# A change to a kernel

A Trainium2 kernel in raw Bass. Each change is traced through the code before it is run; then its result is given, and at the end why.

## The inputs

From the reference program:

~~~python
D_MODEL = 1024
BATCH = 1
SEQ = 1024
DEPTH = 1
DEC_BATCH = 8
DEC_SEQ = 8
PAST_LEN = 256
PAGE_SIZE = 128
HEAD_DIM = 64
N_HEADS = D_MODEL // HEAD_DIM
H_A = (3 * N_HEADS) // 8
G_B = N_HEADS // 4
H_C = N_HEADS - H_A - G_B
W_A = H_A * HEAD_DIM
W_B = G_B * HEAD_DIM
W_C = H_C * HEAD_DIM
MIX_WIDTH = W_A + W_B + W_C
GDN_CONV = 4
GDN_CHUNK = 64
CHUNK = 128
FOX_QBLOCK = 128
D_FF = 2816
FFN_CONV = 3
N_IN = 4 * W_A + 2 * H_A + 2 * W_B + 3 * W_C + H_C
EPS = 1e-6
NEG_INF = -1e30
kernel_name = 'hymba_gdn_gmlp_fox_convffn_step'
~~~

The reference program's inputs, by name, type and shape:

~~~text
x_prompt: float32 [1, 1024, 1024]
x_sample: float32 [8, 8, 1024]
state_gdn_conv: float32 [1, 8, 3, 1152]
state_gdn_S: float32 [1, 8, 6, 64, 64]
cache_fox_k: float32 [1, 20, 128, 6, 64]
cache_fox_v: float32 [1, 20, 128, 6, 64]
cache_fox_logf: float32 [1, 20, 128, 6]
state_ffn_conv: float32 [1, 8, 2, 5632]
page_table: int32 [8, 2]
c_prompt: float32 [1, 1024]
c_sample: float32 [8, 1024]
w_ada: float32 [1, 1024, 6144]
b_ada: float32 [1, 6144]
g_pre_mix: float32 [1, 1024]
g_post_mix: float32 [1, 1024]
g_pre_ffn: float32 [1, 1024]
g_post_ffn: float32 [1, 1024]
w_in: float32 [1, 1024, 3218]
w_out: float32 [1, 1024, 1024]
gdn_conv_w: float32 [1, 4, 1152]
gdn_A_log: float32 [1, 6]
gdn_dt_bias: float32 [1, 6]
gdn_norm_g: float32 [1, 64]
chunk_ln_g: float32 [1, 256]
chunk_ln_b: float32 [1, 256]
chunk_w_s: float32 [1, 4, 128, 128]
chunk_b_s: float32 [1, 4, 128]
fox_f_bias: float32 [1, 6]
w_up: float32 [1, 1024, 5632]
ffn_conv_w: float32 [1, 3, 5632]
w_down: float32 [1, 2816, 1024]
~~~

## The kernel

This version passes the check below. Parts that the changes do not touch are left out, as marked.

~~~python
from contextlib import ExitStack
import concourse.bass as bass
import numpy as np
from concourse import mybir
F32 = mybir.dt.float32
BF16 = mybir.dt.bfloat16
F32R = mybir.dt.float32r
I32 = mybir.dt.int32
ACT = mybir.ActivationFunctionType
ALU = mybir.AluOpType
AX = mybir.AxisListType
P = 128
D = 1024
KD = D // P
SEQ = 1024
NT = SEQ // P
NBATCH = 8
SSEQ = 8
NSAMP = NBATCH * SSEQ
TOK = SEQ + NSAMP
# ... lines 21 to 29 left out
KF = D_FF // P
# ... lines 31 to 43 left out
C_ID = 0
# ... lines 45 to 123 left out
    def __init__(self, eng, sem, base=0):
        self.eng, self.sem, self.base, self.n = eng, sem, base, 0
    def link(self, ins, K=None):
# ... lines 127 to 135 left out
    for sem, n in waits:
# ... lines 137 to 146 left out
    def sem(name, ahead=0):
        taken.append(nc.alloc_semaphore(name=name))
        if ahead:
            nc.sync.sem_inc(taken[-1], ahead)
        return taken[-1]
    return sem
def flat(ap):
    return ap.rearrange("p a n -> p (a n)")
class Kernel:
    pass
def modulation(nc, ctx, K):
    with ExitStack() as own:
        sem = stage_semaphores(nc, own)
        sb = lambda n, s, d=F32: own.enter_context(nc.sbuf_tensor(n, s, d))
# ... lines 161 to 167 left out
        ps = [own.enter_context(nc.psum_tensor(f"mod_ps{i}", [P, 512], F32)) for i in range(2)]
# ... lines 169 to 227 left out
        def _(act):
            act.wait_ge(c_in, 16)
            act.activation(csT[:], cT[:], ACT.Silu).then_inc(c_silu, 1)
            def evict(g, k, first):
# ... lines 232 to 235 left out
                act.activation(mr[:, k], ps[k][0:NSEQ, :], ACT.Copy).then_inc(mod_out, 1)
# ... lines 237 to 242 left out
        def _(dve):
# ... lines 244 to 249 left out
            for n, (shift, scale) in enumerate(((0, 1), (3, 4))):
                dve.scalar_tensor_tensor(
                    K.gain[:, n], modT[:, scale * KD:(scale + 1) * KD, :], 1.0,
                    K.gpre[:, n, :].unsqueeze(2).broadcast_to([P, KD, NSEQ]), ALU.add, ALU.mult).then_inc(g_done, 1)
# ... lines 254 to 273 left out
def token_projection(nc, ctx, K):
    with ExitStack() as own:
        sem = stage_semaphores(nc, own)
        sb = lambda n, s, d=F32: own.enter_context(nc.sbuf_tensor(n, s, d))
        xt = K.xt
        junk = sb("tp_junk", [P, D])
        hs = sb("tp_hs", [P, 2, KD, P])
        uv = sb("tp_uv", [P, 2, 2 * W_B])
        ss = sb("tp_ss", [P, 2, 4])
# ... lines 283 to 297 left out
        x_in = K.x_in
        small_in = sem("tp_small_in")
        sumsq, ms_set, r_set, xn_set, x_turned = sem("sumsq"), sem("ms_set"), sem("r_set"), sem("xn_set"), sem("x_turned")
# ... lines 301 to 305 left out
        half_set, ws_set, v_out, cv_out = sem("half_set"), sem("ws_set"), sem("v_out"), sem("cv_out")
# ... lines 307 to 311 left out
        def _(sp):
            def load(t, k, rows=P):
                sp.dma_start(xt[0:rows, k], K.x[bass.ds(t * P, rows)]).then_inc(x_in[k], 16)
# ... lines 315 to 318 left out
            def step(t, k, rows, nxt):
# ... lines 320 to 327 left out
                sp.dma_start(K.scr_tok[bass.ds(t * P, rows)], tok[0:rows, k]).then_inc(tok_out[k], 16)
# ... lines 329 to 353 left out
        def _(pool):
            pool.memset(mhalf[:], -0.5).then_inc(half_set, 1)
            pool.wait_ge(half_set, 1)
# ... lines 357 to 362 left out
            def stage(t, k, rows):
                wait_apart(pool, K, (sumsq, t + 1))
                pool.tensor_scalar(ss[0:rows, k, 1:2], ss[0:rows, k, 0:1], 1.0 / D, EPS, ALU.mult, ALU.add).then_inc(ms_set, 1)
                pool.wait_ge(ms_set, t + 1)
                pool.tensor_tensor(ss[0:rows, k, 2:3], ss[0:rows, k, 1:2], mhalf[0:rows], ALU.pow).then_inc(r_set, 1)
            def copy_h(t, k, rows):
                pool.wait_ge(h_set, t + 1)
                pool.tensor_copy(K.hT[:, :, bass.ds(t * P, rows)], hs[:, k, :, 0:rows]).then_inc(h_copied, 1)
            def step(t, k, rows, nxt):
# ... lines 372 to 376 left out
                pool.tensor_scalar(mv[0:rows, 2:3], mv[0:rows, 1:2], EPS, None, ALU.add).then_inc(ln_v, 1)
# ... lines 378 to 382 left out
        def _(act):
            def stage(t, k, rows):
                act.wait_ge(x_in[k], 8 * (t - k) + 16)
                act.activation(junk[0:rows], xt[0:rows, k], ACT.Square, accum_out=ss[0:rows, k, 0:1]).then_inc(sumsq, 1)
                act.wait_ge(r_set, t + 1)
                act.activation(xt[0:rows, k], xt[0:rows, k], ACT.Copy, scale=ss[0:rows, k, 2:3]).then_inc(xn_set, 1)
            def step(t, k, rows, nxt):
# ... lines 390 to 399 left out
                act.activation(v_of(t, rows), psV[0:rows, 0:W_C].rearrange("p (j b d) -> p j b d", j=PAIRS, b=2),
                               ACT.Copy).then_inc(vc_set, 1)
            tiles(act, stage, step)
        @block.vector
        def _(dve):
# ... lines 405 to 419 left out
            def step(t, k, rows, nxt):
# ... lines 421 to 436 left out
                dve.tensor_tensor(v, v, lnb[0:rows], ALU.add).then_inc(vln_set, 1)
# ... lines 438 to 445 left out
        def _(pe):
# ... lines 447 to 453 left out
            def gemm(t, ps, k, rows, part, sem_):
# ... lines 455 to 481 left out
def feature_projection(nc, ctx, K):
    with ExitStack() as own:
        sem = stage_semaphores(nc, own)
        sb = lambda n, s, d=F32: own.enter_context(nc.sbuf_tensor(n, s, d))
        RING = 4
# ... lines 487 to 503 left out
        ps = [own.enter_context(nc.psum_tensor(f"fp_ps{i}", [P, 3, 512], F32)) for i in range(2)]
# ... lines 505 to 512 left out
        sq_set, n_mm, r_set = sem("fp_sq_set"), sem("fp_n_mm"), sem("fp_r_set")
# ... lines 514 to 522 left out
        def _(sp):
# ... lines 524 to 528 left out
            for i in range(FT):
# ... lines 530 to 538 left out
                if 0 <= a < FT_A:
                    sp.wait_ge(silu_set, a + 1)
                    sp.dma_start(K.scr_qkv[:, a], yb[:, a % 3]).then_inc(q_out[a % 3], 16)
                    if a < NQK:
                        sp.wait_ge(r_set, 3 * a + 3)
# ... lines 544 to 557 left out
        def _(pe):
            def norm(a, p):
                c, w = PIECES[p]
                if p < 2:
                    pe.wait_ge(sq_set, a + 1)
                    after(pe, r_set, 3 * a)
                else:
                    pe.wait_ge(r_set, 3 * a + 1)
# ... lines 566 to 572 left out
            for i in range(FT):
# ... lines 574 to 576 left out
                for kk in range(KD):
# ... lines 578 to 587 left out
                    if 0 <= t <= NT and kk == 1:
                        if t == 0:
                            pe.wait_ge(row_dve, 10)
                            pe.wait_ge(row_in, 32)
                            pe.wait_ge(r_set, 3 * NQK)
# ... lines 593 to 619 left out
        def _(act):
            act.wait_ge(zero_set, 3)
            def evict(i):
# ... lines 623 to 627 left out
                act.activation(zs[:, k, :, TAPS_A - 1:], ps[1 - k][:, 2, 0:NSAMP].rearrange("p (b s) -> p b s", s=SSEQ),
                               ACT.Copy).then_inc(fm_out, 1)
            def silu(i):
                act.wait_ge(conv_set, i + 1)
                act.activation(yb[:, i % 3], yb[:, i % 3], ACT.Silu).then_inc(silu_set, 1)
                if i < NQK:
                    act.wait_ge(silu_set, i + 1)
                    after(act, n_mm, 3 * (i - 1))
                    act.activation(sq[:, i % 2], yb[:, i % 3], ACT.Square).then_inc(sq_set, 1)
# ... lines 637 to 655 left out
            for c in range(FT_C):
# ... lines 657 to 664 left out
                act.activation(K.qkc[:, c, SEQ:TOK], ps[i % 2][:, 2, 0:NSAMP], ACT.Copy, scale=scale).then_inc(fm_out, 1)
# ... lines 666 to 670 left out
        def _(dve):
# ... lines 672 to 694 left out
            def norm(a):
                after(dve, r_out[a % 2], 16 * (a // 2))
                for p, (c, w) in enumerate(PIECES):
                    dve.wait_ge(n_mm, 3 * a + p + 1)
                    dve.tensor_scalar(rb[:, a % 2, c:c + w], N_BANK[p][0:2, 0:w], EPS, float(HD) if a < PAIRS else 1.0, ALU.add, ALU.mult)\
                        .then_inc(r_set, 1)
# ... lines 701 to 729 left out
def forgetting_attention(nc, ctx, K):
    with ExitStack() as own:
        sem = stage_semaphores(nc, own)
        sb = lambda n, s, d=F32: own.enter_context(nc.sbuf_tensor(n, s, d))
# ... lines 734 to 744 left out
        c16_set, s_mm, at_chain, max_set, p_set, t_mm, pt_act, pt_dve, pv_mm, dg_set, o_act, o_dve = (
            sem("fa_" + n) for n in "c16_set s_mm at_chain max_set p_set t_mm pt_act pt_dve pv_mm dg_set o_act o_dve".split())
# ... lines 747 to 763 left out
        def spread(eng, n):
# ... lines 765 to 772 left out
            else:
                eng.activation(dst, src, ACT.Copy).then_inc(pt_act, 1)
        def output(eng, q, hh):
# ... lines 776 to 780 left out
            else:
                eng.activation(dst, src, ACT.Copy).then_inc(o_act, 1)
# ... lines 783 to 840 left out
        def _(act):
            def exp(u, hh):
# ... lines 843 to 845 left out
                act.activation(p, p, ACT.Exp, bias=st[:, u % 2, hh, 1:2], accum_out=st[:, u % 2, hh, 2:3]).then_inc(p_set, 1)
# ... lines 847 to 858 left out
        def _(dve):
            dve.tensor_copy(c16[:], K.cst[:, C_ID:C_ID + 2 * P]).then_inc(c16_set, 1)
# ... lines 861 to 875 left out
            def scale(u, hh):
                dve.wait_ge(p_set, 2 * u + hh + 1)
                chain.link(dve.reciprocal(st[:, u % 2, hh, 3:4], st[:, u % 2, hh, 2:3]))
                dve.tensor_scalar(dg[:, u % 2, hh, :], K.ident, st[:, u % 2, hh, 3:4], None, ALU.mult).then_inc(dg_set, 1)
# ... lines 880 to 891 left out
def cached_attention(nc, ctx, K):
    with ExitStack() as own:
        sem = stage_semaphores(nc, own)
        sb = lambda n, s, d=F32: own.enter_context(nc.sbuf_tensor(n, s, d))
# ... lines 896 to 915 left out
        clear, clear_d, q_set, d_set, ca_exp, ca_norm, ca_chain = (
            sem("ca_" + n) for n in "clear clear_d q_set d_set exp norm chain".split())
        ca_s, ca_p, ca_t, ca_pt, ca_v, ca_om, ca_o, ca_out = (
            sem("ca_" + n, 1) for n in "s p t pt v om o out".split())
        block = own.enter_context(nc.Block())
        @block.sync
        def _(sp):
            sp.dma_start(table[:], K.page_table).then_inc(table_in, 16)
            sp.wait_ge(table_in, 16)
            def load(b, k):
                after(sp, ca_v, b)
                for pg in range(NPAGE):
                    v = sp.value_load(table[0:1, bass.ds(b * NPAGE + pg, 1)], min_val=0, max_val=NPOOL - 1)
                    rows = slice(pg * PAGE, (pg + 1) * PAGE)
                    sp.dma_start(kp[:, k, :, rows], K.ckT[bass.ds(v, 1)].rearrange("a p j n -> (a p) j n")).then_inc(page_in[k], 16)
                    sp.dma_start(vp[:, k, pg, :], K.cv[bass.ds(v, 1)].rearrange("a p n -> (a p) n")).then_inc(page_in[k], 16)
                    sp.dma_start(lf[:, k, rows], K.clf[bass.ds(v, 1)].rearrange("a p n -> (a p) n")).then_inc(page_in[k], 16)
# ... lines 933 to 939 left out
        def _(pool):
# ... lines 941 to 943 left out
            def stage(b, k):
# ... lines 945 to 954 left out
                pool.tensor_copy(mk[:, k, PAST:KEYS], K.cst[0:R, bass.ds(b * NSAMP + C_CAUS, NSAMP)]).then_inc(q_set, 1)
# ... lines 956 to 1000 left out
        def _(act):
            with act.Fori(0, NBATCH // 2) as i:
                for k in range(2):
                    b = 2 * i + k
                    act.wait_ge(ca_p, b + 2)
                    act.activation(pb[:, k], pb[:, k], ACT.Exp, bias=st[:, k, 1:2], accum_out=st[:, k, 2:3]).then_inc(ca_exp, 1)
                for k in range(2):
# ... lines 1008 to 1011 left out
                    act.activation(pt[0:NSAMP, k, NPAGE, :], psT[k][0:NSAMP, NPAGE * R:3 * R], ACT.Copy).then_inc(ca_pt, 1)
# ... lines 1013 to 1047 left out
def delta_rule(nc, ctx, K):
    with ExitStack() as own:
        sem = stage_semaphores(nc, own)
        sb = lambda n, s, d=F32: own.enter_context(nc.sbuf_tensor(n, s, d))
# ... lines 1052 to 1081 left out
        ss = sb("dr_ss", [P, 3, H])
# ... lines 1083 to 1089 left out
        Q = {(0, 0): bank[0], (1, 0): bank[1], (0, 1): bank[2], (1, 1): bank[3]}
        bank_k, bank_v = bank[4], bank[5]
        A, B = bank[0:2], bank[2:4]
        C = bank[4:8]
        (dc_in, s0_in, init, m16_set, kv_mm, kv_out, e_mm, e_set, g_mm, la_set, sub_chain, sub_set, bt_init) = (
            sem("dr_" + n) for n in "dc_in s0_in init m16_set kv_mm kv_out e_mm e_set g_mm la_set sub_chain sub_set bt_init".split())
        (ex_set, ex0_set, x_mm, x_set, y_mm, t_set, tt_set, tt6_set, kq_mm, r_set, r_chain, oq_set, vn_mm, vn_set, s_mm, o_mm,
         s2_set, s_set, osb_set, sq_set, red_set, rn_chain, rn_set, oo_set, og_set, ot_mm, h_set) = (
            sem("dr_" + n) for n in ("ex_set ex0_set x_mm x_set y_mm t_set tt_set tt6_set kq_mm r_set r_chain oq_set vn_mm vn_set s_mm "
                                     "o_mm s2_set s_set osb_set sq_set red_set rn_chain rn_set oo_set og_set ot_mm h_set").split())
        sk_mm, sk_set, pick_set, st_mm, s0_scaled, s0_set, s_out = (
            sem("dr_" + n) for n in "sk_mm sk_set pick_set st_mm s0_scaled s0_set s_out".split())
        g_in, la_out, la_in = ([sem(f"dr_{n}{k}") for k in range(3)] for n in ("g_in", "la_out", "la_in"))
# ... lines 1103 to 1128 left out
        def _(sp):
            sp.dma_start(dc[:], K.dcst_d).then_inc(dc_in, 16)
            def load(i):
                n, c0 = SIZE[i], START[i]
                after(sp, g_mm, 4 * (i - 2))
                sp.dma_start(stg[:, i % 3, :, 0:n], K.scr_qkv[:, :, c0:c0 + n]).then_inc(g_in[i % 3], 16)
# ... lines 1135 to 1161 left out
            def again(i):
# ... lines 1163 to 1170 left out
                sp.dma_start(stg[:, i % 3, 0:2 * PAIRS, 0:n], K.scr_qkv[:, 0:2 * PAIRS, c0:c0 + n]).then_inc(g_in[i % 3], 16)
# ... lines 1172 to 1215 left out
        def _(pool):
# ... lines 1217 to 1247 left out
            def norm(i):
                n = SIZE[i]
                pool.wait_ge(red_set, i + 1)
                pool.tensor_scalar(ss[0:n, 1], ss[0:n, 0], 1.0 / HD, EPS, ALU.mult, ALU.add).then_inc(rn_chain, 1)
                pool.wait_ge(rn_chain, i + 1)
                pool.tensor_tensor(ss[0:n, 2], ss[0:n, 1], mhalf[0:n], ALU.pow).then_inc(rn_set, 1)
            def gate(i):
# ... lines 1255 to 1257 left out
                pool.tensor_tensor(flat(oo[0:n]), flat(oo[0:n]), tok[0:n, i % 2, 0:W_A], ALU.mult).then_inc(og_set, 1)
# ... lines 1259 to 1283 left out
        def _(pe):
            def turn_kv(i):
                n = SIZE[i]
                pe.wait_ge(g_in[i % 3], 16 * (i // 3 + 1))
# ... lines 1288 to 1292 left out
            def decays(i):
                n, c0 = SIZE[i], START[i]
                mask = mk16 if n == P else mk8
                for b, (e, x, nh) in enumerate(BANK):
                    after(pe, la_set, 4 * (i - 1) + b + 1)
                    ps = Q[e, x]
# ... lines 1299 to 1368 left out
            def state_products(i):
                n = SIZE[i]
                pe.wait_ge(g_in[i % 3], 16 * ((NP + i) // 3 + 1))
# ... lines 1372 to 1382 left out
            def new_values(i):
                n = SIZE[i]
                ps = C[2] if i else C[3]
                pe.wait_ge(r_set, i + 1)
# ... lines 1387 to 1396 left out
            def outputs(i):
                n = SIZE[i]
                ps = C[2] if i else C[3]
# ... lines 1400 to 1422 left out
            def sample_states():
                pe.wait_ge(s0_in, 16)
                pe.wait_ge(kv_out, 2 * NP)
                pe.wait_ge(g_in[0], 16 * 4)
# ... lines 1427 to 1488 left out
        def _(act):
# ... lines 1490 to 1520 left out
            def values(i):
# ... lines 1522 to 1526 left out
                act.activation(flat(vn[0:n]), (C[2] if i else C[3])[0:n, 0:W_A], ACT.Copy).then_inc(vn_set, 1)
            def square(i):
# ... lines 1529 to 1531 left out
                act.activation(sq[0:n], osb[0:n], ACT.Square).then_inc(sq_set, 1)
            def mixed(i):
                n, c0 = SIZE[i], START[i]
                act.wait_ge(ot_mm, i + 1)
                act.activation(K.hT[:, 0:3, c0:c0 + n], C[0][:, 0:3 * n].rearrange("p (j c) -> p j c", j=3), ACT.Copy).then_inc(h_set, 1)
                act.activation(K.hT[:, 3:5, c0:c0 + n], C[1][:, 0:2 * n].rearrange("p (j c) -> p j c", j=2), ACT.Copy).then_inc(h_set, 1)
# ... lines 1538 to 1569 left out
        def _(dve):
# ... lines 1571 to 1589 left out
            def t_of(i, l, g):
# ... lines 1591 to 1593 left out
                dve.tensor_tensor(T[:, i % 2, g::2], T[:, i % 2, g::2], a, ALU.subtract).then_inc(t_set, 1)
                dve.wait_ge(y_mm, 10 * p + 4 * l + 2 * g + 2)
                dve.tensor_tensor(TT[:, i % 2, g::2], TT[:, i % 2, g::2], b, ALU.subtract).then_inc(tt_set, 1)
            def residual(i):
# ... lines 1598 to 1600 left out
                if i:
                    for e in range(2):
                        ps = C[e][:, 0:192].rearrange("p (h d) -> p h d", h=G3)
# ... lines 1604 to 1608 left out
                dve.tensor_tensor(R[0:n], bv[0:n, i], R1[0:n], ALU.subtract).then_inc(r_set, 1)
                if i:
                    for e in range(2):
                        ps = C[e][:, 192:384].rearrange("p (h d) -> p h d", h=G3)
# ... lines 1613 to 1616 left out
            def scaled(i):
# ... lines 1618 to 1620 left out
                dve.tensor_tensor(oo[0:n], osb[0:n], by_head(ss[0:n, 2], n), ALU.mult).then_inc(oo_set, 1)
            def out(i):
# ... lines 1623 to 1627 left out
                dve.tensor_tensor(flat(osb[0:n]), flat(oq[0:n]), (C[2] if i else C[3])[0:n, 0:W_A], ALU.add).then_inc(osb_set, 1)
            def state(i):
                dve.wait_ge(s_mm, i)
                dve.wait_ge(s2_set, i)
                dve.tensor_tensor(S[:], S2[:], C[3][:, 0:PAIRS * HD].rearrange("p (j v) -> p j v", j=PAIRS), ALU.add).then_inc(s_set, 1)
            def sums(i):
                n = SIZE[i]
                dve.wait_ge(sq_set, i + 1)
                after(dve, rn_set, i)
                dve.tensor_reduce(ss[0:n, 0], sq[0:n], AX.X, ALU.add).then_inc(red_set, 1)
# ... lines 1638 to 1650 left out
            for j in range(PAIRS):
                dve.wait_ge(st_mm, 2 * j + 2)
                dve.wait_ge(s0_scaled, j + 1)
                dve.tensor_tensor(S0[:, j], S0[:, j], C[j][:].rearrange("p (b v) -> p b v", b=NBATCH), ALU.add).then_inc(s0_set, 1)
# ... lines 1655 to 1670 left out
def output_projection(nc, ctx, K):
    with ExitStack() as own:
        sem = stage_semaphores(nc, own)
        sb = lambda n, s, d=F32: own.enter_context(nc.sbuf_tensor(n, s, d))
# ... lines 1675 to 1678 left out
        x1 = sb("op_x1", [P, 2, D])
        xn = sb("op_xn", [P, 2, D])
        junk = sb("op_junk", [P, D])
        ss = sb("op_ss", [P, 2, 8])
        mhalf = sb("op_mhalf", [P, 1])
        gg = sb("op_gg", [P, 2, D])
# ... lines 1685 to 1688 left out
        (g_in, staged, mm, sq_set, r_chain, r_set, x1_chain, x1_set, sq1_set, r1_set, xn_set, turned, h2_set, h2_chain,
         gg_set, half_set, hi_set, lo_set) = (sem("op_" + n) for n in (
             "g_in staged mm sq_set r_chain r_set x1_chain x1_set sq1_set r1_set xn_set turned h2_set h2_chain gg_set "
             "half_set hi_set lo_set").split())
        x_in = [sem("op_x_in0"), sem("op_x_in1")]
# ... lines 1694 to 1704 left out
        def _(sp):
            for kk in range(KD):
                sp.dma_start(wo[:, kk], K.w_out_d[:, kk]).then_inc(w_in[kk], 16)
            sp.dma_start(gp[:], K.gpost_d[0:1].broadcast_to([P, D])).then_inc(g_in, 16)
            sp.dma_start(gg[:, 0], K.scr[0:1, 2 * D:3 * D].broadcast_to([P, D])).then_inc(g_in, 16)
            for b in range(NBATCH):
                sp.dma_start(gg[b * SSEQ:(b + 1) * SSEQ, 1], K.scr[b + 1:b + 2, 2 * D:3 * D].broadcast_to([SSEQ, D]))\
                    .then_inc(g_in, 16)
            def step(t, k, rows):
                after(sp, x1_set, t - 1)
                sp.dma_start(xt[0:rows, k], K.x[bass.ds(t * P, rows)]).then_inc(x_in[k], 16)
            tiles(sp, step)
        @block.gpsimd
        def _(pool):
            pool.memset(mhalf[:], -0.5).then_inc(half_set, 1)
            pool.wait_ge(half_set, 1)
            def stage(t, k, rows):
                after(pool, mm, t - 1)
                pool.tensor_copy(ms[:, k, :, 0:rows], K.hT[:, :, bass.ds(t * P, rows)]).then_inc(staged, 1)
            def step(t, k, rows):
                for i, (ready, out) in enumerate(((sq_set, r_set), (sq1_set, r1_set))):
                    c = 4 * i
                    wait_apart(pool, K, (ready, t + 1))
                    pool.tensor_scalar(ss[0:rows, k, c + 1:c + 2], ss[0:rows, k, c:c + 1], 1.0 / D, EPS, ALU.mult, ALU.add)\
                        .then_inc(r_chain, 1)
                    pool.wait_ge(r_chain, 2 * t + i + 1)
                    pool.tensor_tensor(ss[0:rows, k, c + 2:c + 3], ss[0:rows, k, c + 1:c + 2], mhalf[0:rows], ALU.pow)\
                        .then_inc(out, 1)
            def lo(t, rows):
                pool.wait_ge(hi_set, t + 1)
                pool.tensor_tensor(K.h_lo[:, :, bass.ds(t * P, rows)], h_of[rows][:, :, 0:rows],
                                   K.h_hi[:, :, bass.ds(t * P, rows)], ALU.subtract).then_inc(lo_set, 1)
# ... lines 1737 to 1757 left out
        def _(pe):
            def gemm(t, k, rows):
# ... lines 1760 to 1767 left out
                last.then_inc(mm, 1)
# ... lines 1769 to 1785 left out
        def _(act):
            def step(t, k, rows):
                act.wait_ge(mm, t + 1)
                act.activation(junk[0:rows], psO[k][0:rows, :], ACT.Square, accum_out=ss[0:rows, k, 0:1]).then_inc(sq_set, 1)
                act.wait_ge(x1_set, t + 1)
                act.activation(junk[0:rows], x1[0:rows, k], ACT.Square, accum_out=ss[0:rows, k, 4:5]).then_inc(sq1_set, 1)
                act.dma_start(K.scr_x[bass.ds(t * P, rows)], x1[0:rows, k]).then_inc(x1_out[k], 16)
                act.wait_ge(r1_set, t + 1)
                after(act, turned, t - 1)
                act.activation(xn[0:rows, k], x1[0:rows, k], ACT.Copy, scale=ss[0:rows, k, 6:7]).then_inc(xn_set, 1)
            def hi(t, rows):
                act.wait_ge(h2_set, t + 1)
                act.activation(K.h_hi[:, :, bass.ds(t * P, rows)], h_of[rows][:, :, 0:rows], ACT.Copy).then_inc(hi_set, 1)
# ... lines 1799 to 1811 left out
        def _(dve):
            dve.wait_ge(g_in, 16 * (2 + NBATCH))
            dve.tensor_tensor(gg[:, 0], gg[:, 0], gp[:], ALU.mult)
            dve.tensor_tensor(gg[0:NSAMP, 1], gg[0:NSAMP, 1], gp[0:NSAMP], ALU.mult).then_inc(gg_set, 1)
            dve.wait_ge(gg_set, 1)
            def residual(t, k, rows):
                dve.wait_ge(r_set, t + 1)
# ... lines 1819 to 1825 left out
                dve.wait_ge(x_in[k], 8 * (t - k) + 16)
                dve.tensor_tensor(x1[0:rows, k], x1[0:rows, k], xt[0:rows, k], ALU.add).then_inc(x1_set, 1)
# ... lines 1828 to 1851 left out
def ffn_up(nc, ctx, K, yT):
    with ExitStack() as own:
        sem = stage_semaphores(nc, own)
        sb = lambda n, s, d=F32: own.enter_context(nc.sbuf_tensor(n, s, d))
        RING = 2
        NTILE = 2 * KF
        wu = sb("fu_w", [P, RING, KD, P])
        w_hi = sb("fu_whi", [P, RING, KD, P], F32R)
        w_lo = sb("fu_wlo", [P, RING, KD, P], F32R)
# ... lines 1861 to 1866 left out
        ps = [own.enter_context(nc.psum_tensor(f"fu_ps{i}", [P, 3, 512], F32)) for i in range(2)]
        w_in = [sem(f"fu_w_in{k}") for k in range(RING)]
        w_hi_set, w_lo_set, small_in, mm, out, halo, chain_s, gelu_set, y_set, zero_set, st_out = (sem("fu_" + n) for n in (
# ... lines 1870 to 1879 left out
        def _(sp):
# ... lines 1881 to 1884 left out
            with sp.Fori(1, NTILE // RING) as i:
                for k in range(RING):
                    sp.wait_ge(w_lo_set, RING * (i - 1) + k + 1)
                    sp.dma_start(wu[:, k], K.w_up_d[bass.ds(RING * i + k, 1)].rearrange("a p k n -> (a p) k n"))\
# ... lines 1889 to 1894 left out
        def _(pe):
            def tile(i, slot):
                pe.wait_ge(w_hi_set, i + 1)
                after(pe, out, i - 1)
                for kk in range(KD):
                    for h in (K.h_hi, K.h_lo):
                        for n, (c, size) in enumerate(COLS):
                            pe.matmul(ps[slot][:, n, 0:size], w_hi[:, slot, kk, :], h[:, kk, c:c + size],
                                      start=(kk == 0 and h is K.h_hi), stop=False)
                pe.wait_ge(w_lo_set, i + 1)
                for kk in range(KD):
                    for n, (c, size) in enumerate(COLS):
                        last = pe.matmul(ps[slot][:, n, 0:size], w_lo[:, slot, kk, :], K.h_hi[:, kk, c:c + size],
                                         start=False, stop=(kk == KD - 1))
                last.then_inc(mm, 1)
            pairs(pe, tile)
        @block.gpsimd
        def _(pool):
            for k in range(2):
                pool.memset(zp[:, k, 0:TAPS_F - 1], 0.0).then_inc(zero_set, 1)
            def split(i, k):
                pool.wait_ge(w_hi_set, i + 1)
                after(pool, mm, i - 1)
                pool.tensor_tensor(w_lo[:, k], wu[:, k], w_hi[:, k], ALU.subtract).then_inc(w_lo_set, 1)
            def tile(i, k):
                after(pool, conv_set, i)
                pool.tensor_copy(zs[:, k, :, 0:TAPS_F - 1], prev[:, bass.ds(i, 1)].rearrange("p a b n -> p (a b) n"))\
# ... lines 1922 to 1924 left out
                pool.tensor_copy(flat(pst[:, bass.ds(i, 1)]), zp[:, k, SEQ:SEQ + TAPS_F - 1]).then_inc(copied, 1)
                pool.tensor_copy(prev[:, bass.ds(i, 1)].rearrange("p a b n -> p (a b) n"), zs[:, k, :, SSEQ:])\
                    .then_inc(copied, 1)
            split(0, 0)
            split(1, 1)
            pool.wait_ge(small_in, 32)
            tile(0, 0)
            with pool.Fori(1, KF) as i:
                split(2 * i, 0)
                tile(2 * i - 1, 1)
                split(2 * i + 1, 1)
# ... lines 1936 to 1938 left out
        def _(act):
            act.wait_ge(zero_set, 2)
            def split(i, k):
                act.wait_ge(w_in[k], 8 * (i - k) + 16)
                after(act, mm, i - 1)
                act.activation(w_hi[:, k], wu[:, k], ACT.Copy).then_inc(w_hi_set, 1)
            def evict(i, k):
                act.wait_ge(mm, i + 1)
                after(act, conv_set, i)
                after(act, copied, 2 * i - 1)
                act.activation(zp[:, k, TAPS_F - 1:TAPS_F - 1 + 2 * THIRD].rearrange("p (a n) -> p a n", a=2),
                               ps[k][:, 0:2, 0:THIRD], ACT.Copy)
                act.activation(zp[:, k, TAPS_F - 1 + 2 * THIRD:], ps[k][:, 2, 0:REST], ACT.Copy)
                act.activation(zs[:, k, :, TAPS_F - 1:], ps[k][:, 2, REST:REST + NSAMP].rearrange("p (b s) -> p b s", s=SSEQ),
                               ACT.Copy).then_inc(out, 1)
            def gelu(j):
                act.wait_ge(conv_set, 2 * j + 2)
                act.activation(flat(yT[:, bass.ds(j, 1)]), flat(yT[:, bass.ds(j, 1)]), ACT.Gelu_apprx_tanh).then_inc(gelu_set, 1)
            split(0, 0)
            split(1, 1)
            evict(0, 0)
            with act.Fori(1, KF) as j:
                split(2 * j, 0)
                evict(2 * j - 1, 1)
                gelu(j - 1)
                split(2 * j + 1, 1)
# ... lines 1965 to 1968 left out
        def _(dve):
            dve.wait_ge(small_in, 32)
            def conv(j, k):
                i = 2 * j + k
                chain = Chain(dve, chain_s, i * 4)
                y = yT[:, bass.ds(j, 1)] if k == 0 else cb[:].unsqueeze(1)
                yp = flat(y[:, :, 0:SEQ])
                ys = y[:, :, SEQ:TOK].rearrange("p a (b s) -> p (a b) s", s=SSEQ)
                dve.wait_ge(out, i + 1)
                dve.wait_ge(halo, i + 1)
                for tap in range(TAPS_F):
                    w = flat(cw[:, bass.ds(i, 1), tap:tap + 1])
                    a, b = zp[:, k, tap:tap + SEQ], zs[:, k, :, tap:tap + SSEQ]
                    if tap == 0:
                        one = dve.tensor_scalar(yp, a, w, None, ALU.mult)
                        two = dve.tensor_scalar(ys, b, w, None, ALU.mult)
                    else:
                        one = dve.scalar_tensor_tensor(yp, a, w, yp, ALU.mult, ALU.add)
                        two = dve.scalar_tensor_tensor(ys, b, w, ys, ALU.mult, ALU.add)
                    if tap < TAPS_F - 1:
                        one.then_inc(chain_s, 1)
                        chain.n += 1
                        chain.link(two)
                two.then_inc(conv_set, 1)
            def pair(j):
                conv(j, 0)
                conv(j, 1)
                dve.wait_ge(conv_set, 2 * j + 3)
                dve.wait_ge(gelu_set, j + 1)
                y = flat(yT[:, bass.ds(j, 1)])
                dve.tensor_tensor(y, y, cb[:], ALU.mult).then_inc(y_set, 1)
            pair(0)
            with dve.Fori(1, KF) as j:
                pair(j)
def ffn_down(nc, ctx, K, yT):
    with ExitStack() as own:
        sem = stage_semaphores(nc, own)
        sb = lambda n, s, d=F32: own.enter_context(nc.sbuf_tensor(n, s, d))
        RING = 2
        NPASS, TP = 3, 3
        W = TP * P
        wd = sb("fd_w", [P, RING, D])
        w_hi = sb("fd_whi", [P, RING, D], F32R)
        w_lo = sb("fd_wlo", [P, RING, D], F32R)
        y_hi = sb("fd_yhi", [P, RING, W], F32R)
        y_lo = sb("fd_ylo", [P, RING, W], F32R)
        x1 = sb("fd_x1", [P, TP, D])
        yo = sb("fd_yo", [P, TP, D])
        junk = sb("fd_junk", [P, D])
        ss = sb("fd_ss", [P, TP, 4])
# ... lines 2019 to 2033 stand in the diff
                after(sp, lo_set, g - RING + 1)
                sp.dma_start(wd[:, k], K.w_down_d[bass.ds(f, 1)].rearrange("a p n -> (a p) n")).then_inc(w_in[k], 16)
            load(0, 0, 0)
            load(1, 1, 1)
            sp.dma_start(gp[:], K.gpost_d[1:2].broadcast_to([P, D])).then_inc(g_in, 16)
            sp.dma_start(gg[:, 0], K.scr[0:1, 5 * D:6 * D].broadcast_to([P, D])).then_inc(g_in, 16)
            for b in range(NBATCH):
                sp.dma_start(gg[b * SSEQ:(b + 1) * SSEQ, 1], K.scr[b + 1:b + 2, 5 * D:6 * D].broadcast_to([SSEQ, D]))\
                    .then_inc(g_in, 16)
            for p in range(NPASS):
                with sp.Fori(1, KF // 2) as i:
                    for k in range(2):
                        load(2 * i + k, k, 2 * i + k + KF * p)
                if p + 1 < NPASS:
                    for k in range(2):
                        load(k, k, k + KF * (p + 1))
# ... lines 2050 to 2056 stand in the diff
                part(1, 1, 1 + KF * p, p)
                if late and p:
                    late(p - 1)
                with eng.Fori(1, KF // 2) as i:
                    for k in range(2):
                        part(2 * i + k, k, 2 * i + k + KF * p, p)
                if p + 1 < NPASS:
                    part(0, 0, KF * (p + 1), p + 1)
                for n, rows in enumerate(width(p)[1]):
                    finish(p, n, rows)
            if late:
                late(NPASS - 1)
        @block.gpsimd
        def _(pool):
# ... lines 2071 to 2079 stand in the diff
                pool.tensor_scalar(ss[0:rows, k, 1:2], ss[0:rows, k, 0:1], 1.0 / D, EPS, ALU.mult, ALU.add)\
                    .then_inc(r_chain, 1)
                pool.wait_ge(r_chain, t + 1)
                pool.tensor_tensor(ss[0:rows, k, 2:3], ss[0:rows, k, 1:2], mhalf[0:rows], ALU.pow).then_inc(r_set, 1)
# ... lines 2084 to 2098 stand in the diff
            for p in range(NPASS):
                slice_of(p, 0, KF * p, first=True)
                slice_of(p, 1, KF * p + 1)
                with pe.Fori(1, KF // 2 - 1) as i:
                    for k in range(2):
                        slice_of(p, k, 2 * i + k + KF * p)
# ... lines 2105 to 2113 stand in the diff
                act.wait_ge(w_in[k], 8 * (g - k) + 16)
                after(act, mm, g - 1)
# ... lines 2116 to 2128 stand in the diff
                    store(act, TP * p + n)
            slices(act, part, finish, late)
            for n in range(TP):
                act.wait_ge(y_out[n], 16 * NPASS)
# ... lines 2133 to 2142 stand in the diff
                t = TP * p + n
                if t == 0:
                    dve.wait_ge(g_in, 16 * (2 + NBATCH))
                    dve.tensor_tensor(gg[:, 0], gg[:, 0], gp[:], ALU.mult)
                    dve.tensor_tensor(gg[0:NSAMP, 1], gg[0:NSAMP, 1], gp[0:NSAMP], ALU.mult).then_inc(gg_set, 1)
# ... lines 2148 to 2160 stand in the diff
    with ExitStack() as ctx:
        sb = lambda stack, n, s, d=F32, side="left": stack.enter_context(nc.sbuf_tensor(n, s, d, side=side))
        sem = lambda n: ctx.enter_context(nc.semaphore(n))
        K.x, K.cT, K.w_ada, K.b_ada, K.cst_d, K.gpre_d = A["x"], A["cT"], A["w_ada"], A["b_ada"], A["cst"], A["gpre"]
        K.dcst_d = A["dcst"]
        K.w_tm_d, K.gn_d, K.lng_d, K.lnb_d, K.wsT_d, K.wsT8_d, K.bs_d = (A[n] for n in "w_tm gn lng lnb wsT wsT8 bs".split())
        K.w_fm_d, K.gprev_d, K.gconv_d, K.bias_d, K.reset_d = (A[n] for n in "w_fm gprev gconv bias reset".split())
        K.page_table, K.ckT, K.cv, K.clf, K.s0_d = (A[n] for n in "page_table ckT cv clf s0".split())
        K.w_out_d, K.gpost_d, K.w_up_d, K.fprev_d, K.fconv_d, K.w_down_d = (
            A[n] for n in "w_out gpost w_up fprev fconv w_down".split())
        K.y, K.v_out, K.chunk_v, K.p_gconv, K.s_gconv, K.k_out, K.logf_out, K.p_S, K.s_S, K.p_fconv, K.s_fconv = (
            O[n] for n in "y v chunk_v p_gconv s_gconv k logf p_S s_S p_fconv s_fconv".split())
        K.scr = nc.dram_tensor("scr_mod", (NSEQ, 6 * D), F32).ap()
        K.scr_x = nc.dram_tensor("scr_x1", (TOK, D), F32).ap()
        K.scr_tok = nc.dram_tensor("scr_tok", (TOK, W_A + W_B), F32).ap()
        K.scr_qkv = nc.dram_tensor("scr_qkv", (P, FT_A, TOK), F32).ap()
        scr_la = nc.dram_tensor("scr_la", (NT + 1, 2, H_A * (P * P + P)), F32).ap()
        K.la_at = lambda i, n, a: head_squares(scr_la[i, a], n)
        K.la_blocks = lambda i, n: diagonal_blocks(scr_la[i, 1], n)
        K.scr_T = nc.dram_tensor("scr_T", (2, NT + 1, 8 * H_A, 256), F32).ap()
        K.scr_nd = nc.dram_tensor("scr_nd", (H_C, SEQ), F32).ap()
        K.cst_in, K.x_in, K.w_tm_in = sem("cst_in"), [sem("x_in0"), sem("x_in1")], [sem(f"w_tm_in{k}") for k in range(3)]
        K.scr_out = [sem("scr_out0"), sem("scr_out1")]
        with ExitStack() as mixer, ExitStack() as up:
            K.cst = sb(mixer, "cst", [P, C_END], side="right")
            K.gpre = sb(mixer, "gpre", [P, 2, KD], side="right")
            K.gain = sb(mixer, "gain", [P, 2, KD, NSEQ], side="right")
            K.shift = sb(mixer, "shift", [P, 2, KD, NSEQ], side="right")
            K.hT = sb(mixer, "hT", [P, KD, TOK], side="right")
            K.ident, K.tri = K.cst[:, C_ID:C_ID + P], K.cst[:, C_TRI:C_TRI + P]
            K.tri8 = K.cst[0:NSAMP, C_TRI8:C_TRI8 + NSAMP]
            with ExitStack() as mix:
                K.rows = sb(mix, "rows", [P, TOK])
                K.tm = sb(mix, "tm", [P, NT + 1, 5 * H_A])
                K.ec = sb(mix, "ec", [P, NT + 1, 3 * H_A])
                K.gl = sb(mix, "gl", [P, PAIRS, 16])
                with ExitStack() as group_c:
# ... lines 2198 to 2204 left out
                    K.qkc = sb(group_c, "qkc", [P, FT_C, TOK])
# ... lines 2206 to 2210 left out
            K.h_hi, K.h_lo = (sb(up, n, [P, KD, TOK], F32R) for n in ("h_hi", "h_lo"))
            output_projection(nc, ctx, K)
            mixer.close()
            with ExitStack() as ffn:
                yT = sb(ffn, "yT", [P, KF, TOK], side="right")
                ffn_up(nc, ctx, K, yT)
                up.close()
                ffn_down(nc, ctx, K, yT)
# ... lines 2219 to 2223 left out
    rows = ap[0:H_A * (n // 16) * step].rearrange("(q x) -> q x", x=step)[:, 0:16 * n]
    return rows.rearrange("q (r y) -> q r y", r=16)[:, :, 0:16]
OUTS = {
    "y": (TOK, D), "v": (TOK, W_C), "chunk_v": (NSAMP, W_B), "p_gconv": (P, FT_A, TAPS_A - 1),
    "s_gconv": (P, FT_A, NBATCH, TAPS_A - 1), "k": (P, PAIRS, TOK), "logf": (H_C, TOK), "p_S": (P, PAIRS, HD),
    "s_S": (P, PAIRS, NBATCH, HD), "p_fconv": (P, 2 * KF, TAPS_F - 1), "s_fconv": (P, 2 * KF, NBATCH, TAPS_F - 1),
}
def kernel(**inputs):
# ... lines 2232 to 2250 left out
    before = lambda s: np.ascontiguousarray(s.reshape(*s.shape[:2], -1, P).transpose(3, 2, 0, 1))
    arrays = {
# ... lines 2253 to 2257 left out
        "gpre": np.stack([part(a["g_pre_mix"][0]), part(a["g_pre_ffn"][0])], 1),
# ... lines 2259 to 2286 left out
    rows = lambda v: v.transpose(2, 1, 0).reshape(1, 1, v.shape[2], -1)
    srows = lambda v: v.transpose(2, 3, 1, 0).reshape(1, NBATCH, v.shape[3], -1)
    back = lambda v: v.reshape(*v.shape[:-1], KF, 2, P).swapaxes(-3, -2).reshape(v.shape)
    k = r["k"].transpose(2, 1, 0).reshape(TOK, H_C, HD)
# ... lines 2291 to 2303 left out
~~~

## The check

Each version is built for the chip and then run in the instruction-level simulator with its race detector on. The run must end, and the outputs must be finite and agree with the reference within bounds. A version can fail by a data race, a semaphore race, a deadlock, NaN or inf, wrong values, a read of memory that it has not written, or a refusal by the build. The simulator fills memory that was never written with NaN and refuses most reads of bytes that still belong to an earlier tile.

## Change 1, to the kernel above

~~~diff
--- before.py
+++ after.py
@@ -2019,15 +2019,21 @@
         mhalf = sb("fd_mhalf", [P, 1])
         gg = sb("fd_gg", [P, 2, D])
         gp = sb("fd_gp", [P, D])
+        both = sb("fd_both", [P, D])
+        stack = sb("fd_stack", [P, NSAMP])
+        ps_s = own.enter_context(nc.psum_tensor("fd_ps_s", [P, D], F32))
         ps = [own.enter_context(nc.psum_tensor(f"fd_ps{i}", [P, D], F32)) for i in range(TP)]
         w_in = [sem(f"fd_w_in{k}") for k in range(RING)]
-        (g_in, x_in, w_hi_set, y_hi_set, lo_set, mm, acc, sq_set, r_chain, r_set, out_chain, out_set, gg_set, half_set) = (
-            sem("fd_" + n) for n in "g_in x_in w_hi_set y_hi_set lo_set mm acc sq_set r_chain r_set out_chain out_set gg_set half_set".split())
+        (g_in, x_in, w_hi_set, y_hi_set, lo_set, mm, acc, sq_set, r_chain, r_set, out_chain, out_set, gg_set, half_set,
+         both_set, stack_set, fold_mm) = (
+            sem("fd_" + n) for n in "g_in x_in w_hi_set y_hi_set lo_set mm acc sq_set r_chain r_set out_chain out_set gg_set half_set both_set stack_set fold_mm".split())
         y_out = [sem(f"fd_y_out{n}") for n in range(TP)]
         block = own.enter_context(nc.Block())
         def width(p):
-            sizes = [P if TP * p + n < NT else NSAMP for n in range(TP)]
+            sizes = [NSAMP if TP * p + n == 0 else P for n in range(TP)]
             return sum(sizes), sizes
+        def first_token(t):
+            return (t - 1) * P if t else SEQ
         @block.sync
         def _(sp):
             def load(f, k, g):
@@ -2050,7 +2056,7 @@
                 for n, rows in enumerate(width(p)[1]):
                     t = TP * p + n
                     after(sp, out_set, t - TP + 1)
-                    sp.dma_start(x1[0:rows, n], K.scr_x[t * P:t * P + rows]).then_inc(x_in, 16)
+                    sp.dma_start(x1[0:rows, n], K.scr_x[first_token(t):first_token(t) + rows]).then_inc(x_in, 16)
         def slices(eng, part, finish, late=None):
             part(0, 0, 0, 0)
             for p in range(NPASS):
@@ -2071,9 +2077,13 @@
             pool.memset(mhalf[:], -0.5).then_inc(half_set, 1)
             pool.wait_ge(half_set, 1)
             def part(f, k, g, p):
-                w = width(p)[0]
                 after(pool, mm, g - 1)
-                pool.tensor_copy(y_hi[:, k, 0:w], flat(yT[:, bass.ds(f, 1), p * W:p * W + w])).then_inc(y_hi_set, 1)
+                if p == 0:
+                    pool.tensor_copy(y_hi[:, k, 0:NSAMP], flat(yT[:, bass.ds(f, 1), SEQ:TOK]))
+                    pool.tensor_copy(y_hi[:, k, P:W], flat(yT[:, bass.ds(f, 1), 0:W - P])).then_inc(y_hi_set, 1)
+                else:
+                    c = first_token(TP * p)
+                    pool.tensor_copy(y_hi[:, k], flat(yT[:, bass.ds(f, 1), c:c + W])).then_inc(y_hi_set, 1)
             def finish(p, n, rows):
                 t, k = TP * p + n, n
                 pool.wait_ge(sq_set, t + 1)
@@ -2084,15 +2094,25 @@
             slices(pool, part, finish)
         @block.tensor
         def _(pe):
+            def fold():
+                pe.wait_ge(stack_set, 1)
+                for c in range(0, D, 512):
+                    last = pe.matmul(ps_s[0:NSAMP, c:c + 512], stack[:], both[:, c:c + 512], start=True, stop=True)
+                last.then_inc(fold_mm, 1)
             def slice_of(p, k, g, first=False, end=False):
                 pe.wait_ge(lo_set, g + 1)
                 for n in range(TP):
-                    if first and p:
+                    if first and p == 1 and n == 0:
+                        pe.wait_ge(both_set, 1)
+                    elif first and p:
+                        if p == 1 and n == 1:
+                            fold()
                         pe.wait_ge(out_chain, TP * (p - 1) + n + 1)
-                    for m, (w, y) in enumerate(((w_hi, y_hi), (w_hi, y_lo), (w_lo, y_hi))):
+                    products = ((w_hi, y_hi), (w_lo, y_hi)) if p == 0 and n == 0 else ((w_hi, y_hi), (w_hi, y_lo), (w_lo, y_hi))
+                    for m, (w, y) in enumerate(products):
                         for c in range(0, D, 512):
                             last = pe.matmul(ps[n][:, c:c + 512], y[:, k, n * P:(n + 1) * P], w[:, k, c:c + 512],
-                                             start=(first and m == 0), stop=(end and m == 2))
+                                             start=(first and m == 0), stop=(end and m == len(products) - 1))
                     if end and n < TP - 1:
                         last.then_inc(acc, 1)
                 last.then_inc(mm, 1)
@@ -2105,9 +2125,9 @@
                 slice_of(p, 0, KF * p + KF - 2)
                 slice_of(p, 1, KF * p + KF - 1, end=True)
         def store(act, t):
-            rows = P if t < NT else NSAMP
+            rows = P if t else NSAMP
             act.wait_ge(out_set, t + 1)
-            act.dma_start(K.y[t * P:t * P + rows], yo[0:rows, t % TP]).then_inc(y_out[t % TP], 16)
+            act.dma_start(K.y[first_token(t):first_token(t) + rows], yo[0:rows, t % TP]).then_inc(y_out[t % TP], 16)
         @block.scalar
         def _(act):
             def part(f, k, g, p):
@@ -2116,13 +2136,17 @@
                 act.activation(w_hi[:, k], wd[:, k], ACT.Copy).then_inc(w_hi_set, 1)
             def finish(p, n, rows):
                 t = TP * p + n
-                if n < TP - 1:
+                if t == 0:
+                    act.wait_ge(acc, 1)
+                    act.activation(both[:], ps[0][:], ACT.Copy).then_inc(both_set, 1)
+                    act.wait_ge(fold_mm, 1)
+                elif n < TP - 1:
                     act.wait_ge(acc, (TP - 1) * p + n + 1)
                 else:
                     act.wait_ge(mm, KF * (p + 1))
                 after(act, sq_set, t)
                 after(act, out_chain, t - TP + 1)
-                act.activation(junk[0:rows], ps[n][0:rows, :], ACT.Square, accum_out=ss[0:rows, n, 0:1])\
+                act.activation(junk[0:rows], (ps[n] if t else ps_s)[0:rows, :], ACT.Square, accum_out=ss[0:rows, n, 0:1])\
                     .then_inc(sq_set, 1)
             def late(p):
                 for n in range(TP):
@@ -2133,10 +2157,14 @@
         @block.vector
         def _(dve):
             def part(f, k, g, p):
-                w = width(p)[0]
                 dve.wait_ge(y_hi_set, g + 1)
                 after(dve, mm, g - 1)
-                dve.tensor_tensor(y_lo[:, k, 0:w], flat(yT[:, bass.ds(f, 1), p * W:p * W + w]), y_hi[:, k, 0:w], ALU.subtract)
+                if p == 0:
+                    dve.tensor_tensor(y_hi[:, k, NSAMP:P], flat(yT[:, bass.ds(f, 1), SEQ:TOK]), y_hi[:, k, 0:NSAMP], ALU.subtract)
+                    dve.tensor_tensor(y_lo[:, k, P:W], flat(yT[:, bass.ds(f, 1), 0:W - P]), y_hi[:, k, P:W], ALU.subtract)
+                else:
+                    c = first_token(TP * p)
+                    dve.tensor_tensor(y_lo[:, k], flat(yT[:, bass.ds(f, 1), c:c + W]), y_hi[:, k], ALU.subtract)
                 dve.wait_ge(w_hi_set, g + 1)
                 dve.tensor_tensor(w_lo[:, k], wd[:, k], w_hi[:, k], ALU.subtract).then_inc(lo_set, 1)
             def finish(p, n, rows):
@@ -2148,13 +2176,14 @@
                     dve.wait_ge(gg_set, 1)
                 dve.wait_ge(r_set, t + 1)
                 after(dve, y_out[n], 16 * p)
-                dve.scalar_tensor_tensor(yo[0:rows, n], ps[n][0:rows, :], ss[0:rows, n, 2:3], gg[0:rows, 0 if t < NT else 1],
+                dve.scalar_tensor_tensor(yo[0:rows, n], (ps[n] if t else ps_s)[0:rows, :], ss[0:rows, n, 2:3], gg[0:rows, 0 if t else 1],
                                          ALU.mult, ALU.mult).then_inc(out_chain, 1)
             def late(p):
                 dve.wait_ge(out_chain, TP * (p + 1))
                 dve.wait_ge(x_in, 16 * TP * (p + 1))
                 for n, rows in enumerate(width(p)[1]):
                     dve.tensor_tensor(yo[0:rows, n], yo[0:rows, n], x1[0:rows, n], ALU.add).then_inc(out_set, 1)
+            dve.tensor_tensor(stack[:], K.ident[:, 0:NSAMP], K.ident[:, NSAMP:P], ALU.add).then_inc(stack_set, 1)
             slices(dve, part, finish, late)
 def build(nc, A, O):
     K = Kernel()
~~~

### Trace

1. Diff, hunk by hunk.
   - Adds SBUF `both` [128,1024] and `stack` [128,64] in F32, PSUM `ps_s` [128,1024], and semaphores `both_set`, `stack_set`, `fold_mm`.
   - `width` makes tile 0 the sample tile (64 rows). `first_token` maps t=0 to 1024 and t≥1 to (t-1)*128.
   - SP: the `x1` load uses `first_token`.
   - Pool `part`: in pass 0 fills `y_hi` columns 0:64 and 128:384; later passes fill all 384.
   - PE: `fold()`; new waits in `slice_of` at p=1; two products for p=0, n=0.
   - `store`: new rows and address.
   - ACT `finish`: at t=0 copies `ps[0]` to `both`, waits `fold_mm`, squares `ps_s`.
   - DVE `part`: in pass 0 writes the low part into `y_hi` columns 64:128 and `y_lo` 128:384. `finish` reads `ps_s` at t=0 and picks a different `gg` index. `stack` is made from `K.ident` before `slices`.

2. Space. PSUM: `ps_s` is 4096 B, two banks. Three `ps` take six banks. Eight in all, exactly 16 KiB. SBUF in this stage grows by 4096+256 B. Printed tensors: wd, w_hi, w_lo, gg 32768; y_hi, y_lo 6144; x1, yo 24576; junk, gp 8192; ss and mhalf 52; new 4352; together 76084. `yT` is 22*1088*4 = 95744. The total of 171828 is far below the roughly 208 KiB usable.

3. Token map. Pass 0: t=0 covers tokens 1024..1087, t=1 and 2 cover 0..255, and `yT[..., 0:W-P]` is 0:256. Pass 1: c=`first_token(3)`=256, up to 640. Pass 2: c=640, up to 1024. Every token is covered once. `store`, the `x1` load and `gg[..., 0 if t else 1]` follow the same map, and `gg[0:NSAMP, 1]` holds the sample gates.

4. Are the products right for tile 0? Stationary columns 0:64 hold hi, 64:128 hold lo. `(w_hi, y_hi), (w_lo, y_hi)` give rows r = hi·(w_hi+w_lo) and r+64 = lo·(w_hi+w_lo). Adding rows r and r+64 gives the sample result, including the small lo·lo term. The start flag falls on m=0 and stop on m=1, per bank. The sum is intended through `stack`, which must be I[p,m]+I[p,64+m].

5. Is `y_hi` slot k written while in use? Pool has `after(pool, mm, g - 1)`; DVE has `dve.wait_ge(y_hi_set, g + 1)` and the same `mm` wait. For g=2, k=0, mm≥1 says slice 0 ended. PE reads after `lo_set` g+1, incremented by the third DVE instruction, behind the two y writes on a strict FIFO engine. Pool's first copy carries no increment, but each Q7 core does its share of it before its share of the second, whose increment needs all eight cores. DVE's read columns and write columns in `y_hi` are disjoint. Both SBUF inputs start at partition 0.

6. Can PE, ACT and DVE wait in a ring at the pass change? PE at p=1 first needs `lo_set` ≥ 23 (g=22). `slices` calls `part(0, 0, KF * (p + 1), p + 1)` before any `finish`, so ACT, Pool and DVE supply it once mm reaches 21. Then PE waits `both_set` 1; ACT reaches that copy after its part, with `acc` ≥ 1 given at the end of pass 0. PE runs n=0, then `fold()` at n=1 before `wait_ge(out_chain, 2)`. ACT passes `fold_mm`, squares, Pool raises `r_set`, and DVE gives `out_chain` 1 then 2. No ring forms.

7. Is `ps[0]` overwritten early? Its only pass-0 reader is now the ACT copy that raises `both_set`, and PE waits for it. `ps[1]` waits out_chain 2, `ps[2]` waits 3, and pass 2 waits 4, 5, 6. `ps_s` is written once by `fold`, read by ACT after `fold_mm`, and by DVE after `r_set` 1, which follows `sq_set`. No two engines meet in its banks.

8. Operands of `fold`: `stack` and `both` are both F32 in SBUF, output 64x512 per bank, start and stop set. `both` has its full 128 rows written because `ps[0]` has all 128 rows written. The `both_set` wait comes earlier on PE at n=0. `stack_set` comes from DVE's first instruction. Legal and ordered.

9. What does `K.ident` name when `stack` is formed? `K.ident` is `K.cst[:, C_ID:C_ID + P]`, and `K.cst = sb(mixer, "cst", [P, C_END], side="right")`. In `build`: `output_projection(nc, ctx, K)`, then `mixer.close()`, then `yT = sb(ffn, "yT", [P, KF, TOK], side="right")`, then `ffn_up`, `up.close()`, `ffn_down`. So the allocation behind `K.cst` has ended before `ffn_down` begins.

10. Who owns those bytes? `cst` is the first printed right-side tensor, so it sits at the right end, and `yT`, the first right-side tensor after `mixer.close()`, starts from the same end with 95744 B per partition. C_END is in unprinted lines, but constants of identity, masks and the like need less than 23936 floats. The identity's 512 B then lie inside `yT`. Nothing printed between the close and `ffn_down` reloads an identity, and the original `ffn_down` lines never use `K.ident`.

11. What values are there? `ffn_up` writes each `yT[:, j]` in full: `yp` covers 0:1024 and `ys` 1024:1088, then the gelu and the final multiply. The bytes are therefore initialised and finite, and `ffn_down` only reads `yT`, so no concurrent writer makes a race. `stack` becomes sums of two FFN activations instead of ones and zeros.

12. Effect: `fold` gives `ps_s` = garbageᵀ·`both`, a mix of all sample rows. The square, `pow` -0.5 and gain normalise it to ordinary size, which stays finite with EPS. `y` rows 1024..1087 then differ from the reference by order of the gated term. Prompt rows stay right.

13. Weighing. Ordering, banks, space and token map all close. The stale identity is met on every schedule. Since the aliased bytes are validly written `yT` data, a plain wrong result is the likeliest form; a refusal of the stale handle or of the read is the lesser possibility. Forecast: finite but wrong sample outputs.

Verdict before the run: it gives wrong values (chance of passing: 4 in 100).

### Result

The version read memory that it had not written, or went out of bounds.

~~~text
RuntimeError: Attempt to read data for sbuf tensor cst (id: 6) accessed memory that's potentially conflicting with
  - yT (line 2191, 
~~~

## Trying a fix

Steps 9 and 10 found this: the message's `cst` (id: 6) is the tensor behind `K.ident`, and its `yT` (line 2191, where the text is cut) owns the bytes. The `stack` line set it off. A repair must supply an identity living in `ffn_down`.

~~~diff
--- before.py
+++ after.py
@@ -2022,7 +2022,9 @@
         both = sb("fd_both", [P, D])
         stack = sb("fd_stack", [P, NSAMP])
+        ident = sb("fd_ident", [P, P])
         ps_s = own.enter_context(nc.psum_tensor("fd_ps_s", [P, D], F32))
         ps = [own.enter_context(nc.psum_tensor(f"fd_ps{i}", [P, D], F32)) for i in range(TP)]
         w_in = [sem(f"fd_w_in{k}") for k in range(RING)]
+        id_in = sem("fd_id_in")
         (g_in, x_in, w_hi_set, y_hi_set, lo_set, mm, acc, sq_set, r_chain, r_set, out_chain, out_set, gg_set, half_set,
          both_set, stack_set, fold_mm) = (
@@ -2042,4 +2044,5 @@
             load(0, 0, 0)
             load(1, 1, 1)
+            sp.dma_start(ident[:], K.cst_d[:, C_ID:C_ID + P]).then_inc(id_in, 16)
             sp.dma_start(gp[:], K.gpost_d[1:2].broadcast_to([P, D])).then_inc(g_in, 16)
             sp.dma_start(gg[:, 0], K.scr[0:1, 5 * D:6 * D].broadcast_to([P, D])).then_inc(g_in, 16)
@@ -2184,5 +2187,6 @@
                 for n, rows in enumerate(width(p)[1]):
                     dve.tensor_tensor(yo[0:rows, n], yo[0:rows, n], x1[0:rows, n], ALU.add).then_inc(out_set, 1)
-            dve.tensor_tensor(stack[:], K.ident[:, 0:NSAMP], K.ident[:, NSAMP:P], ALU.add).then_inc(stack_set, 1)
+            dve.wait_ge(id_in, 16)
+            dve.tensor_tensor(stack[:], ident[:, 0:NSAMP], ident[:, NSAMP:P], ALU.add).then_inc(stack_set, 1)
             slices(dve, part, finish, late)
 def build(nc, A, O):
~~~

`ident` belongs to this stage and is filled from `K.cst_d` before DVE passes `id_in` at 16, so no read touches `cst`. SP issues that load without waiting for a consumer, so no ring forms. It costs 512 B and one semaphore, both affordable. The main risk is the layout of `K.cst_d`, which likely matches `K.cst` column for column; its load is left out. Steps 4 to 8 otherwise hold, so a pass is likely. Chance of passing: 87 in 100.

The patched version passed the check.

The pass confirms that the stage-owned `ident` cures the fault and that `K.cst_d` holds the identity at those columns, which the try had taken from a left-out line. The patched version was not run on a chip. The whole change is kept, at 512 B and one semaphore; the `id_in` wait is the order that the new load needs. The try said that a repair must supply an identity living in `ffn_down`. That is stricter than the rule, because an identity allocated on any stack that stays open through `ffn_down` would also serve.

## Why change 1 failed

The deciding rule is the simulator's ownership check on reads, from the printed check. The message shows that it also covers an old handle whose bytes a later tensor holds. Before the change, the printed lines of `ffn_down` never read `K.ident`, so the closed allocation did no harm.

A chip has no owner check. `ffn_up` fills all of `yT` before this stage, so the overlapping read would return activations, and `fold` would give wrong sample rows. That outcome is not run.

The trace in hindsight. Steps 9 and 10 reached the cause. Step 11 is true as far as it goes: the bytes "are therefore initialised and finite". Step 13 went wrong when it concluded from this that a plain wrong result was likeliest and treated "a refusal of the stale handle or of the read" as "the lesser possibility". That gave too little weight to the simulator's ownership check.

The printed check says that the simulator "refuses most reads of bytes that still belong to an earlier tile". Here the owner is a later tensor read through an old handle, the same kind of ownership mismatch. The refused read is DVE's first instruction in this stage, before the stage stores any of `y`, so wrong values could not be met first. Step 12 describes a chip's likely result, not the check's.

The SBUF sum of 171828 bytes recounts correctly, and the `both_set`, `fold_mm` and `out_chain` order holds. The patched version kept that order and passed.

To carry over. When a change makes a later stage read a tensor kept on a shared object, compare the closing of its allocation stack with that stage's call. If the bytes have been reallocated and the new owner has written them, forecast for most reads the simulator's ownership refusal before any wrong value.
